# Tidying of unused names, the expert affinity-row broadcast helper and a conditional wait in the modulation matmuls

A Trainium2 kernel in raw Bass, reviewed for correctness before it was run.

## The reference

~~~python
import math
import jax, jax.numpy as jnp
from jax import lax
import numpy as np
D_MODEL = 1024
BATCH = 1
SEQ = 128
DEPTH = 2
DEC_BATCH = 1
DEC_SEQ = 1024
PAST_LEN = 128
GRID_W = 64
N_RET_LAYERS = (DEPTH + 1) // 2
N_ATT_LAYERS = DEPTH // 2
HY_W = D_MODEL // 2
HY_EMB = 33
HY_BANDS = (HY_EMB - 1) // 2
HY_FF = 64
HY_TARGET = 1e-2
HY_FAST = 0.3
HY_SLOW = 1.5
RET_W = D_MODEL // 2
RET_HEADS = 4
RET_HEAD_DIM = RET_W // RET_HEADS
RET_CHUNK = 128
DIFF_HEADS = 8
DIFF_HEAD_DIM = D_MODEL // (2 * DIFF_HEADS)
Q_BLOCK = 128
ROPE_BASE = 10000.0
N_EXPERTS = 16
EC_FACTOR = 2
EXPERT_FF = 1024
EVEN_IN = 3 * HY_W + 4 * RET_W
EPS = 1e-6
kernel_name = "hyena_retnet_diffattn_ec_diffusion_step"
def rms_norm(x, g):
    xf = x.astype(jnp.float32)
    y = xf * lax.rsqrt(jnp.mean(xf * xf, axis=-1, keepdims=True) + EPS)
    return (y * g).astype(x.dtype)
def ada_modulation(cond, w, b):
    m = jax.nn.silu(cond) @ w + b
    m = m.reshape(cond.shape[:-1] + (1, 6, D_MODEL))
    return [m[..., i, :] for i in range(6)]
def short_conv3(x, w, b):
    xp = jnp.pad(x, ((0, 0), (1, 1), (0, 0)))
    return xp[:, :-2] * w[0] + xp[:, 1:-1] * w[1] + xp[:, 2:] * w[2] + b
def hyena_filters(L, f1w, f1b, fr1, f2w, f2b, fr2, f3w):
    pos = jnp.arange(L, dtype=jnp.float32)
    t = pos / (L - 1)
    w = 2.0 * math.pi * pos / L
    f = jnp.linspace(1e-4, HY_BANDS - 1, HY_BANDS, dtype=jnp.float32)
    wf = w[:, None] * f[None, :]
    feat = jnp.concatenate([t[:, None], jnp.cos(wf), -jnp.sin(wf)], axis=-1)
    h = jnp.sin(fr1 * (feat @ f1w + f1b))
    h = jnp.sin(fr2 * (h @ f2w + f2b))
    h = (h @ f3w).astype(jnp.float32).reshape(L, 2, 2, HY_W)
    deltas = jnp.linspace(math.log(HY_TARGET) / HY_SLOW, math.log(HY_TARGET) / HY_FAST, HY_W, dtype=jnp.float32)
    window = jnp.exp(-t[:, None] * jnp.abs(deltas)[None, :])
    h = h * window[:, None, None, :]
    h = h / (jnp.sum(jnp.abs(h), axis=(0, 2), keepdims=True) + EPS)
    fwd, bwd = h[:, :, 0], h[:, :, 1]
    kern = jnp.concatenate([fwd, jnp.zeros((1, 2, HY_W), jnp.float32), bwd[1:][::-1]], axis=0)
    return jnp.transpose(kern, (1, 0, 2))
def long_conv(z, kern, bias):
    L = z.shape[1]
    zf = z.astype(jnp.float32)
    Z = jnp.fft.rfft(zf, n=2 * L, axis=1)
    K = jnp.fft.rfft(kern, n=2 * L, axis=0)
    y = jnp.fft.irfft(Z * K[None], n=2 * L, axis=1)[:, :L]
    return (y + zf * bias).astype(z.dtype)
def hyena(u, short_w, short_b, f1w, f1b, fr1, f2w, f2b, fr2, f3w, hbias):
    L = u.shape[1]
    u = short_conv3(u, short_w, short_b)
    v, x1, x2 = jnp.split(u, 3, axis=-1)
    kern = hyena_filters(L, f1w, f1b, fr1, f2w, f2b, fr2, f3w)
    z = long_conv(v, kern[0], hbias[0]) * x1
    z = long_conv(z, kern[1], hbias[1]) * x2
    return z
def retention_chunked(q, k, v, log_g, s0):
    B, L, H, _ = q.shape
    nc = L // RET_CHUNK
    def to_chunks(t):
        return t.reshape(B, nc, RET_CHUNK, H, t.shape[-1]).transpose(1, 0, 3, 2, 4)
    qc, kc, vc = to_chunks(q), to_chunks(k), to_chunks(v)
    i = jnp.arange(RET_CHUNK, dtype=jnp.float32)
    diff = i[:, None] - i[None, :]
    decay_mask = jnp.where(diff[None] >= 0, jnp.exp(log_g[:, None, None] * jnp.maximum(diff, 0.0)[None]), 0.0)
    q_decay = jnp.exp(log_g[:, None] * (i + 1.0))[..., None]
    k_decay = jnp.exp(log_g[:, None] * (RET_CHUNK - 1.0 - i))[..., None]
    chunk_decay = jnp.exp(log_g * RET_CHUNK)[:, None, None]
    def step(s, qkv):
        qi, ki, vi = qkv
        scores = jnp.einsum("bhid,bhjd->bhij", qi, ki) * decay_mask
        inner = jnp.einsum("bhij,bhjv->bhiv", scores, vi)
        cross = jnp.einsum("bhid,bhdv->bhiv", qi * q_decay, s)
        s_new = s * chunk_decay + jnp.einsum("bhjd,bhjv->bhdv", ki * k_decay, vi)
        return s_new, inner + cross
    s_fin, out = lax.scan(step, s0, (qc, kc, vc))
    out = out.transpose(1, 0, 3, 2, 4).reshape(B, L, H, -1)
    return out, s_fin
def head_group_norm(o):
    mu = jnp.mean(o, axis=-1, keepdims=True)
    var = jnp.mean(jnp.square(o - mu), axis=-1, keepdims=True)
    return (o - mu) * lax.rsqrt(var + EPS)
def even_mixer(h, s0, w_in, short_w, short_b, f1w, f1b, fr1, f2w, f2b, fr2, f3w, hbias, decay_logit, w_out):
    B, L, _ = h.shape
    proj = h @ w_in
    hy_in, q, k, v, g = jnp.split(proj, [3 * HY_W, 3 * HY_W + RET_W, 3 * HY_W + 2 * RET_W, 3 * HY_W + 3 * RET_W], axis=-1)
    y_hy = hyena(hy_in, short_w, short_b, f1w, f1b, fr1, f2w, f2b, fr2, f3w, hbias)
    def heads(t):
        return t.reshape(B, L, RET_HEADS, RET_HEAD_DIM).astype(jnp.float32)
    q, k, v = heads(q), heads(k) * (RET_HEAD_DIM ** -0.5), heads(v)
    log_g = jax.nn.log_sigmoid(decay_logit.astype(jnp.float32))
    o_f, s_f = retention_chunked(q, k, v, log_g[0], s0[:, 0])
    o_b, s_b = retention_chunked(q[:, ::-1], k[:, ::-1], v[:, ::-1], log_g[1], s0[:, 1])
    o = head_group_norm(o_f + o_b[:, ::-1])
    y_ret = (jax.nn.silu(g.astype(jnp.float32)) * o.reshape(B, L, RET_W)).astype(h.dtype)
    y = jnp.concatenate([y_hy, y_ret], axis=-1) @ w_out
    return y, jnp.stack([s_f, s_b], axis=1)
def axial_rope(x):
    L = x.shape[1]
    rows = L // GRID_W
    row = jnp.repeat(jnp.arange(rows, dtype=jnp.float32), GRID_W)
    col = jnp.tile(jnp.arange(GRID_W, dtype=jnp.float32), rows)
    half = x.shape[-1] // 2
    quarter = half // 2
    freqs = ROPE_BASE ** (-jnp.arange(quarter, dtype=jnp.float32) / quarter)
    def rot(xh, p):
        ang = p[:, None] * freqs[None, :]
        cos = jnp.cos(ang)[None, :, None, None, :]
        sin = jnp.sin(ang)[None, :, None, None, :]
        a, b = xh[..., :quarter].astype(jnp.float32), xh[..., quarter:].astype(jnp.float32)
        return jnp.concatenate([a * cos - b * sin, a * sin + b * cos], axis=-1)
    return jnp.concatenate([rot(x[..., :half], row), rot(x[..., half:], col)], axis=-1).astype(x.dtype)
def diff_project(h, w_in):
    B, L, _ = h.shape
    q, k, v = jnp.split(h @ w_in, 3, axis=-1)
    return (q.reshape(B, L, DIFF_HEADS, 2, DIFF_HEAD_DIM),
            k.reshape(B, L, DIFF_HEADS, 2, DIFF_HEAD_DIM),
            v.reshape(B, L, DIFF_HEADS, 2 * DIFF_HEAD_DIM))
def diff_attention(q, k, v, lam):
    B, Lq, H, _, d = q.shape
    nb = Lq // Q_BLOCK
    qb = q.reshape(B, nb, Q_BLOCK, H, 2, d).transpose(1, 0, 2, 3, 4, 5)
    scale = d ** -0.5
    def block(qi):
        s = jnp.einsum("bqhmd,bkhmd->bhmqk", qi, k).astype(jnp.float32) * scale
        p = jax.nn.softmax(s, axis=-1)
        a = p[:, :, 0] - lam * p[:, :, 1]
        return jnp.einsum("bhqk,bkhe->bqhe", a.astype(v.dtype), v)
    o = lax.map(block, qb)
    return o.transpose(1, 0, 2, 3, 4).reshape(B, Lq, H, 2 * d)
def diff_lambda(lq1, lk1, lq2, lk2, lam_init):
    return (jnp.exp(jnp.sum(lq1 * lk1).astype(jnp.float32))
            - jnp.exp(jnp.sum(lq2 * lk2).astype(jnp.float32)) + lam_init)
def diff_output(o, subln_g, lam_init, w_out):
    B, L = o.shape[:2]
    o = rms_norm(o, subln_g) * (1.0 - lam_init)
    return o.reshape(B, L, D_MODEL).astype(w_out.dtype) @ w_out
def odd_context(h, w_in, lam, lam_init, subln_g, w_out):
    B, L, _ = h.shape
    q, k, v = diff_project(h, w_in)
    o = diff_attention(q, k, v, lam)
    return diff_output(o, subln_g, lam_init, w_out), k.reshape(B, L, DIFF_HEADS, 2 * DIFF_HEAD_DIM), v
def odd_latent(h, ck, cv, w_in, lam, lam_init, subln_g, w_out):
    q, k, v = diff_project(h, w_in)
    q, k = axial_rope(q), axial_rope(k)
    B, Lc = ck.shape[:2]
    keys = jnp.concatenate([ck.reshape(B, Lc, DIFF_HEADS, 2, DIFF_HEAD_DIM).astype(k.dtype), k], axis=1)
    vals = jnp.concatenate([cv.astype(v.dtype), v], axis=1)
    o = diff_attention(q, keys, vals, lam)
    return diff_output(o, subln_g, lam_init, w_out)
def expert_choice_ffn(h, w_router, wg, wu, wd):
    N, D = h.shape
    cap = EC_FACTOR * N // N_EXPERTS
    aff = jax.nn.softmax((h @ w_router).astype(jnp.float32), axis=-1)
    gate, idx = lax.top_k(aff.T, cap)
    xs = h[idx]
    hid = jax.nn.silu(jnp.einsum("ecd,edf->ecf", xs, wg)) * jnp.einsum("ecd,edf->ecf", xs, wu)
    out = jnp.einsum("ecf,efd->ecd", hid, wd) * gate[..., None].astype(h.dtype)
    return jnp.zeros_like(h).at[idx.reshape(-1)].add(out.reshape(-1, D))
def setup_inputs(seed: int = 0) -> dict:
    key = jax.random.key(seed)
    ks = iter(jax.random.split(key, 48))
    def nrm(shape, scale):
        return jax.random.normal(next(ks), shape, jnp.float32) * scale
    D, R, A = D_MODEL, N_RET_LAYERS, N_ATT_LAYERS
    base_logit = jnp.asarray(np.log(2.0 ** (5 + np.arange(RET_HEADS)) - 1.0), jnp.float32)
    return {
        "x_prompt": nrm((BATCH, SEQ, D), 1.0),
        "x_sample": nrm((DEC_BATCH, DEC_SEQ, D), 1.0),
        "state_ret": nrm((DEC_BATCH, R, 2, RET_HEADS, RET_HEAD_DIM, RET_HEAD_DIM), 1.0),
        "cache_k": nrm((DEC_BATCH, A, PAST_LEN, DIFF_HEADS, 2 * DIFF_HEAD_DIM), 1.0),
        "cache_v": nrm((DEC_BATCH, A, PAST_LEN, DIFF_HEADS, 2 * DIFF_HEAD_DIM), 1.0),
        "c": nrm((DEC_BATCH, D), 1.0),
        "c_ctx": nrm((D,), 1.0),
        "w_mod": nrm((DEPTH, D, 6 * D), D ** -0.5),
        "b_mod": nrm((DEPTH, 6 * D), 0.01),
        "norm1_g": 1.0 + nrm((DEPTH, D), 0.05),
        "norm2_g": 1.0 + nrm((DEPTH, D), 0.05),
        "w_in_even": nrm((R, D, EVEN_IN), D ** -0.5),
        "hy_short_w": nrm((R, 3, 3 * HY_W), 3 ** -0.5),
        "hy_short_b": nrm((R, 3 * HY_W), 0.01),
        "hy_f1_w": nrm((R, HY_EMB, HY_FF), HY_EMB ** -0.5),
        "hy_f1_b": nrm((R, HY_FF), 0.01),
        "hy_freq1": 1.0 + nrm((R, HY_FF), 0.1),
        "hy_f2_w": nrm((R, HY_FF, HY_FF), HY_FF ** -0.5),
        "hy_f2_b": nrm((R, HY_FF), 0.01),
        "hy_freq2": 1.0 + nrm((R, HY_FF), 0.1),
        "hy_f3_w": nrm((R, HY_FF, 4 * HY_W), HY_FF ** -0.5),
        "hy_bias": nrm((R, 2, HY_W), 0.1),
        "ret_decay": base_logit + nrm((R, 2, RET_HEADS), 0.1),
        "w_out_even": nrm((R, D, D), D ** -0.5),
        "w_in_odd": nrm((A, D, 3 * D), D ** -0.5),
        "lam_q1": nrm((A, DIFF_HEAD_DIM), 0.1),
        "lam_k1": nrm((A, DIFF_HEAD_DIM), 0.1),
        "lam_q2": nrm((A, DIFF_HEAD_DIM), 0.1),
        "lam_k2": nrm((A, DIFF_HEAD_DIM), 0.1),
        "subln_g": 1.0 + nrm((A, 2 * DIFF_HEAD_DIM), 0.05),
        "w_out_odd": nrm((A, D, D), D ** -0.5),
        "moe_router": nrm((DEPTH, D, N_EXPERTS), D ** -0.5),
        "moe_wg": nrm((DEPTH, N_EXPERTS, D, EXPERT_FF), D ** -0.5),
        "moe_wu": nrm((DEPTH, N_EXPERTS, D, EXPERT_FF), D ** -0.5),
        "moe_wd": nrm((DEPTH, N_EXPERTS, EXPERT_FF, D), EXPERT_FF ** -0.5),
        "final_g": 1.0 + nrm((D,), 0.05),
    }
def reference(x_prompt, x_sample, state_ret, cache_k, cache_v, c, c_ctx, w_mod, b_mod, norm1_g, norm2_g,
              w_in_even, hy_short_w, hy_short_b, hy_f1_w, hy_f1_b, hy_freq1, hy_f2_w, hy_f2_b, hy_freq2,
              hy_f3_w, hy_bias, ret_decay, w_out_even, w_in_odd, lam_q1, lam_k1, lam_q2, lam_k2, subln_g,
              w_out_odd, moe_router, moe_wg, moe_wu, moe_wd, final_g):
    xp, xs = x_prompt, x_sample
    Bp, Lp, _ = xp.shape
    Bs, Ls, _ = xs.shape
    new_ret, new_k, new_v = [], [], []
    for l in range(DEPTH):
        sh1p, sc1p, g1p, sh2p, sc2p, g2p = ada_modulation(c_ctx, w_mod[l], b_mod[l])
        sh1s, sc1s, g1s, sh2s, sc2s, g2s = ada_modulation(c, w_mod[l], b_mod[l])
        hp = rms_norm(xp, norm1_g[l]) * (1.0 + sc1p) + sh1p
        hs = rms_norm(xs, norm1_g[l]) * (1.0 + sc1s) + sh1s
        i = l // 2
        if l % 2 == 0:
            params = (w_in_even[i], hy_short_w[i], hy_short_b[i], hy_f1_w[i], hy_f1_b[i], hy_freq1[i],
                      hy_f2_w[i], hy_f2_b[i], hy_freq2[i], hy_f3_w[i], hy_bias[i], ret_decay[i], w_out_even[i])
            s0 = jnp.zeros((Bp, 2, RET_HEADS, RET_HEAD_DIM, RET_HEAD_DIM), jnp.float32)
            yp, st = even_mixer(hp, s0, *params)
            ys, _ = even_mixer(hs, state_ret[:, i].astype(jnp.float32), *params)
            new_ret.append(st)
        else:
            lam_init = 0.8 - 0.6 * math.exp(-0.3 * l)
            lam = diff_lambda(lam_q1[i], lam_k1[i], lam_q2[i], lam_k2[i], lam_init)
            yp, kc, vc = odd_context(hp, w_in_odd[i], lam, lam_init, subln_g[i], w_out_odd[i])
            ys = odd_latent(hs, cache_k[:, i], cache_v[:, i], w_in_odd[i], lam, lam_init, subln_g[i], w_out_odd[i])
            new_k.append(kc)
            new_v.append(vc)
        xp = xp + g1p * yp
        xs = xs + g1s * ys
        hp = rms_norm(xp, norm2_g[l]) * (1.0 + sc2p) + sh2p
        hs = rms_norm(xs, norm2_g[l]) * (1.0 + sc2s) + sh2s
        fp = expert_choice_ffn(hp.reshape(Bp * Lp, D_MODEL), moe_router[l], moe_wg[l], moe_wu[l], moe_wd[l])
        fs = expert_choice_ffn(hs.reshape(Bs * Ls, D_MODEL), moe_router[l], moe_wg[l], moe_wu[l], moe_wd[l])
        xp = xp + g2p * fp.reshape(Bp, Lp, D_MODEL)
        xs = xs + g2s * fs.reshape(Bs, Ls, D_MODEL)
    y_prompt = rms_norm(xp, final_g)
    y_sample = rms_norm(xs, final_g)
    new_state_ret = jnp.stack(new_ret, axis=1)
    new_cache_k = jnp.stack(new_k, axis=1)
    new_cache_v = jnp.stack(new_v, axis=1)
    return (y_prompt, y_sample, new_state_ret, new_cache_k, new_cache_v)
_drawn_inputs = setup_inputs
def setup_inputs(seed=0):
    import zlib
    import numpy as np
    out = dict(_drawn_inputs(seed))
    spreads = {}
    factors = {'hy_short_b': 32.587,
     'hy_f1_b': 18.616,
     'hy_freq1': 2.994,
     'hy_f2_b': 33.571,
     'hy_freq2': 12.779,
     'lam_k1': 8.0,
     'subln_g': 2.736}
    for name, (base, spread) in spreads.items():
        noise = np.random.default_rng([zlib.crc32(name.encode()), seed]).standard_normal(out[name].shape)
        drawn = base * np.exp(spread * noise) if base else spread * noise
        out[name] = __import__('jax').numpy.asarray(drawn.astype(out[name].dtype))
    for name, factor in factors.items():
        out[name] = (out[name] * factor).astype(out[name].dtype)
    return out
~~~

## The kernel before

This version passed the check below.

Parts that the change does not touch are left out, as marked.

~~~python
from contextlib import ExitStack
import math
import numpy as np
import concourse.bass as bass
from concourse import mybir
ALU = mybir.AluOpType
ACT = mybir.ActivationFunctionType
AX = mybir.AxisListType
F32 = mybir.dt.float32
I32 = mybir.dt.int32
U32 = mybir.dt.uint32
P = 128
D = 1024
DK = D // P
LAT, CTX = 1024, 128
NT = LAT + CTX
T = NT // P
HW = 512
RH = 4
AH = 8
NE = 16
CAPL, CAPC = 2 * LAT // NE, 2 * CTX // NE
CAP = CAPL + CAPC
EPS = 1e-6
NS = 4
U = 4096
LAM_INIT = 0.8 - 0.6 * math.exp(-0.3)
SCRATCH = 2048
MAGIC = 12582912.0
def tables():
    def order(L):
        return np.concatenate([np.arange(0, L, 2), np.arange(1, L, 2)])
    t = {}
    n = order(LAT).astype(np.float64)
    w = 2 * np.pi * (np.arange(512) + 0.5) / (2 * LAT)
    for name, f in (("cos", np.cos), ("sin", np.sin)):
        m = f(n[:, None] * w[None, :])
        t["fwd_" + name] = m.reshape(8, P, 512).transpose(1, 0, 2)
        t["inv_" + name] = (m.T / LAT).reshape(4, P, LAT).transpose(1, 0, 2)
    nc_ = np.arange(CTX, dtype=np.float64)
    wc = 2 * np.pi * (np.arange(CTX) + 0.5) / (2 * CTX)
    a = nc_[:, None] * wc[None, :]
    t["ctx_dft"] = np.stack([np.cos(a), np.sin(a), np.cos(a).T / CTX, np.sin(a).T / CTX], 1)
    feats, wins = [], []
    for L in (LAT, CTX):
        pos = np.arange(L, dtype=np.float32)
        tt = pos / np.float32(L - 1)
        ww = np.float32(2.0 * math.pi) * pos / np.float32(L)
        f = np.linspace(1e-4, 15, 16, dtype=np.float32)
        wf = ww[:, None] * f[None, :]
        ft = np.concatenate([tt[:, None], np.cos(wf), -np.sin(wf)], -1)
        dl = np.linspace(math.log(1e-2) / 1.5, math.log(1e-2) / 0.3, HW, dtype=np.float32)
        wn = np.exp(-tt[:, None] * np.abs(dl)[None, :])
        o = order(L) if L == LAT else np.arange(L)
        feats.append(ft[o])
        wins.append(wn[o])
    t["feat"] = np.concatenate(feats, 0).T
    t["window"] = np.concatenate(wins, 0).reshape(T, P, HW).transpose(1, 0, 2)
    i = np.arange(P, dtype=np.float64)
    dji = i[None, :] - i[:, None]
    t["decay"] = np.stack([np.maximum(dji, 0), np.maximum(-dji, 0), dji >= 0, dji <= 0,
                           np.broadcast_to(i[None, :] + 1, (P, P)), np.broadcast_to(P - i[None, :], (P, P))], 1)
    small = np.zeros((P, 16))
    small[:, 0] = P - 1 - i
    small[:, 1] = i
    small[:, 12] = i % 32 == 0
    small[:, 13] = i % 32 == 1
    small[:, 2:11] = i[:, None] + P * np.arange(T)[None, :]
    t["small"] = small
    t["ident"] = np.eye(P)
    t["pick"] = i[:, None] % 32 == np.arange(NE)[None, :]
    t["lower"] = (dji < 0)
    t["iota"] = np.broadcast_to(i[None, :], (P, P))
    fr = (10000.0 ** (-np.arange(16, dtype=np.float32) / np.float32(16))).astype(np.float32)
    tok = np.arange(LAT)
    d = np.arange(P) % 64
    where = np.where((d // 32)[:, None] == 0, (tok // 64)[None, :], (tok % 64)[None, :]).astype(np.float32)
    ang = where * fr[d % 16][:, None]
    sign = np.where((d % 32) < 16, -1.0, 1.0)[:, None]
# ... lines 80 to 87 left out
def build(nc, a, out, tab):
    with ExitStack() as ctx:
        def sb(name, shape, dt=F32):
            return ctx.enter_context(nc.sbuf_tensor(name, shape, dt))
# ... lines 92 to 108 left out
        def s(name):
            name = common(name)[0]
            if name not in made:
                made[name] = ctx.enter_context(nc.semaphore(name))
# ... lines 113 to 142 left out
        ps = ctx.enter_context(nc.psum_tensor("ps", [P, 8, 512], F32))
        def bank(b, n=1):
            return ps[:, b:b + n, :].rearrange("p b n -> p (b n)")
        xd = nc.dram_tensor("x_res", [NT, D], F32, kind="Internal").ap()
        xn_d = nc.dram_tensor("x_normed", [NT, D], F32, kind="Internal").ap()
        ud = nc.dram_tensor("hy_u", [12, P, NT], F32, kind="Internal").ap()
        kd = nc.dram_tensor("hy_spec", [2, 2, P, U], F32, kind="Internal").ap()
        kcd = nc.dram_tensor("hy_spec_ctx", [P, 2, 2, HW], F32, kind="Internal").ap()
        aftd = nc.dram_tensor("aff_t", [NE, NT], F32, kind="Internal").ap()
# ... lines 152 to 160 left out
        for o in range(2):
            hy_units.append([unit(tab["fwd0"]), unit(tab["fwd1"]),
                             unit(kd[o, 0], ("f.spec_out", 16 * 4 * (o + 1))), unit(kd[o, 1], None),
                             unit(tab["inv0"]), unit(tab["inv1"])])
        oute_units = w_units(a["w_out_even"][0], [0, 512])
        exp_units = {}
        def expert_src(l, e, j):
            w = a[("moe_wg", "moe_wu", "moe_wg", "moe_wu", "moe_wd", "moe_wd")[j]]
            c = (0, 0, 512, 512, 0, 512)[j]
            return w[l, e, :, c:c + 512]
        exp_units[0] = len(units)
        units += [None] * (6 * NE)
        odd_units = w_units(a["w_in_odd"][0], range(0, 3072, 512))
        outo_units = w_units(a["w_out_odd"][0], [0, 512])
        exp_units[1] = len(units)
        units += [None] * (6 * NE)
        def slot(n):
            return ring[:, n % NS, :]
        def landed(eng, n, more=0):
            eng.wait_ge(*at(f"slot{n % NS}_landed", 16 * (n // NS + 1) + more))
        def free(ins, n):
            ins.then_inc(s(f"slot{n % NS}_free"), 1)
        hTv = hT[:, :].rearrange("p (k t) -> p k t", k=DK)
        yTv = yT[:, :].rearrange("p (k t) -> p k t", k=DK)
        X = big[:, 0:T * D].rearrange("p (t d) -> p t d", t=T)
        XN = big[:, T * D:2 * T * D].rearrange("p (t d) -> p t d", t=T)
        FH = big[:, 0:9216].rearrange("p (t d c) -> p t d c", t=T, d=2)
        FS = big[:, 9216:18432].rearrange("p (t d c) -> p t d c", t=T, d=2)
        fwd_c = hT[:, 0:4096].rearrange("p (t k) -> p t k", t=8)
        fwd_s = hT[:, 4096:8192].rearrange("p (t k) -> p t k", t=8)
        facc = hT[:, 8192:9216].rearrange("p (g c) -> p g c", g=2)
        win = yT[:, 0:4608].rearrange("p (t c) -> p t c", t=T)
        featT = yT[0:33, 4608:4608 + NT]
        harg = yT[0:64, 5760:5760 + NT]
        hrnd = yT[0:64, 6912:6912 + NT]
        h2T = yT[0:64, 8064:8064 + NT]
        f1w = big[0:33, 256:320]
        f2w = big[0:64, 320:384]
        fstage = big[:, 0:4096].rearrange("p (b f c) -> p b f c", b=2, f=4)
        fstagec = big[:, 4096:5120].rearrange("p (f c) -> p f c", f=2)
        ftmp = big[:, 5120:7168].rearrange("p (f c) -> p f c", f=4)
        f3w = misc[0:64, :]
        habs = [big[:, 9216 + 512 * i:9728 + 512 * i] for i in range(2)]
        mrow = [yT[:, 4608 + 512 * i:5120 + 512 * i] for i in range(2)]
        qT = big[:, 0:4608].rearrange("p (h t) -> p h t", h=4)
        kT = big[:, 4608:9216].rearrange("p (h t) -> p h t", h=4)
        vtok = big[:, 9216:13824].rearrange("p (t c) -> p t c", t=T)
        gtok = big[:, 13824:18432].rearrange("p (t c) -> p t c", t=T)
        ktok = hT[:, 0:4608].rearrange("p (t c) -> p t c", t=T)
        sbwd = hT[:, 4608:8704].rearrange("p (c n) -> p c n", c=8)
        sfwd = hT[:, 8704:9216]
        raw = [yT[:, i * NT:(i + 1) * NT] for i in range(2)]
        ubuf = [yT[:, (2 + i) * NT:(3 + i) * NT] for i in range(2)]
        rtab = yT[:, 6912:7680].rearrange("p (a n) -> p a n", a=6)
        lamv = yT[:, 7680:7936].rearrange("p (a n) -> p a n", a=4)
        rarg = yT[:, 5760:6272]
        rmask = misc[:, 0:512]
        qdec = misc[:, 512:1536].rearrange("p (d n) -> p d n", d=2)
        sm = [yT[:, i * 512:(i + 1) * 512] for i in range(2)]
        qfb = [yT[:, i:i + 1024].rearrange("p (d n) -> p d n", d=2) for i in (1024, 3072)]
        vdec = yT[:, 2048:3072].rearrange("p (d n) -> p d n", d=2)
        sctx = yT[:, 3072:4096].rearrange("p (d n) -> p d n", d=2)
        bnb = yT[:, 4096:4312].rearrange("p (j c) -> p j c", c=6)
        zT = [big[:, i * 4608:(i + 1) * 4608].rearrange("p (c t) -> p c t", c=4) for i in range(3)]
        vt = big[:, 13824:18432].rearrange("p (t c) -> p t c", t=T)
        spec = hT[:, 0:8192].rearrange("p (k f c) -> p k f c", k=4, f=4)
        specc = hT[:, 8192:9216].rearrange("p (f c) -> p f c", f=2)
        xh = yT[:, 0:2048].rearrange("p (f c) -> p f c", f=4)
        xq = yT[:, 2048:4096].rearrange("p (f c) -> p f c", f=4)
        ht = yT[:, 4096:4608]
        kctx = misc[:, :].rearrange("p (o f c) -> p o f c", o=2, f=2)
        grow = misc[:, :].rearrange("p (g d) -> p g d", g=2)
        kTa = big[:, 0:9216].rearrange("p (h t) -> p h t", h=AH)
        va = big[:, 9216:18432].rearrange("p (t d) -> p t d", t=T)
        qTa = yTv
        cosT = misc[:, 0:1024]
        sinT = misc[:, 1024:2048]
        eb = hT[:, 0:4608].rearrange("p (b m k) -> p b m k", b=2, m=2)
        aT = hT[:, 4608:5760]
        oh = hT[:, 5760:6912].rearrange("p (t d) -> p t d", t=T)
        cv = hT[:, 6912:7936]
        ckT = hT[:, 7936:8960].rearrange("p (h t) -> p h t", h=AH)
        ohs = [oh, misc[:, 0:1152].rearrange("p (t d) -> p t d", t=T)]
        qz = misc[:, 1152:1664].rearrange("p (b m t) -> p b m t", b=2, m=2)
        junk2 = misc[:, 1664:1792]
        ckrow = misc[:, 0:1024]
        xs = [big[:, i * D:(i + 1) * D] for i in range(2)]
        xsc = [big[0:CAPC, (2 + i) * D:(3 + i) * D] for i in range(2)]
        xsT = [big[:, 4096 + i * 1152:4096 + (i + 1) * 1152].rearrange("p (k c) -> p k c", k=8) for i in range(2)]
        hid = big[:, 6400:7552].rearrange("p (k c) -> p k c", k=8)
        sg = [big[:, 7552 + i * CAP:7552 + (i + 1) * CAP] for i in range(3)]
        outT = big[:, 8064:9216].rearrange("p (k c) -> p k c", k=8)
        orow = [big[:, 9216 + i * D:9216 + (i + 1) * D] for i in range(2)]
        orowc = [big[0:CAPC, 11264 + i * D:11264 + (i + 1) * D] for i in range(2)]
        bc = [big[:, 13312 + i * NT:13312 + (i + 1) * NT] for i in range(2)]
        onehot = big[:, 15616:16768].rearrange("p (t n) -> p t n", t=T)
        junk = big[:, 16768:17920]
        aff = yT[:, 0:144].rearrange("p (t e) -> p t e", t=T)
        affm = yT[:, 144:288].rearrange("p (t e) -> p t e", t=T)
        affT = yT[0:NE, 512:512 + NT]
        tg = yT[:, 1664:1664 + 36].rearrange("p (b t c) -> p b t c", b=2, t=T)
        cnt = yT[:, 1700:1727].rearrange("p (t c) -> p t c", t=T)
        rank = yT[:, 1727:1736]
        rowmax = yT[:, 1736:1754].rearrange("p (c t) -> p c t", c=2)
        gate = yT[:, 1754:1762].rearrange("p (b c) -> p b c", b=2)
        idx = yT[:, 1762:1770].bitcast(U32).rearrange("p (b c) -> p b c", b=2)
        lower = yT[:, 1792:1920]
        iota = yT[:, 1920:2048]
        rw = yT[:, 2048:2176]
        pick = yT[:, 2176:2192]
        lpart = yT[:, 2304:2304 + NT]
        by_three = ((0, 1, 2), (3, 4, 5), (6, 7, 8))
        at_first = ((6, 7, 8), (0, 1, 2), (3, 4, 5))
        mods = iter(range(len(mod_units)))
        start_plan = []
        for i in range(2):
            start_plan += [("sine", i, 0), ("mod", next(mods), 0)]
        for o in range(2):
            for j in range(2 * T):
                start_plan.append(("tap", o, j))
                if j % 3 == 2:
                    start_plan.append(("mod", next(mods), 0))
            start_plan.append(("sum", o, 0))
            for j in range(9):
                start_plan.append(("dft", o, j))
                if j % 4 < (3, 2)[o] and j < 8:
                    start_plan.append(("mod", next(mods), 0))
        assert next(mods, None) is None
        even_jobs = ([(even_units[0], "T", c) for c in range(4)] + [(even_units[1], "T", c) for c in range(4)]
                     + [(even_units[2], "N", t) for t in range(T)] + [(even_units[3], "N", t) for t in range(T)]
                     + [(even_units[4 + c // 4], "T", c % 4) for c in range(12)])
        odd_jobs = ([(odd_units[c // 4], "T", c % 4) for c in range(16)]
                    + [(odd_units[4 + u], "N", t) for u in range(2) for t in range(T)])
        steps = [(h, q) for h in range(AH) for q in range(T)]
        head_step = 2
        tev_of, head_tev, tot = [], [], 0
        for h, q in steps:
            tot += 3 if q < 8 else 1
            tev_of.append(tot)
# ... lines 300 to 376 left out
        def _(pool):
# ... lines 378 to 389 left out
                    ld(X[:, t, :], src, f"x{t}.landed")
            for o in range(2):
                if o == 1:
                    pool.wait_ge(*at("f.fold", 2))
                    load_x(a["x_sample"][0], a["x_prompt"][0], (8, 7))
                for kt in range(4):
                    pool.wait_ge(*at("f.spec", 9 * o + 2 * kt + 2))
                    pool.dma_start(kd[o, kt // 2, :, (kt % 2) * 2048:(kt % 2 + 1) * 2048],
                                   fstage[:, kt % 2].rearrange("p f c -> p (f c)")).then_inc(s("f.spec_out"), 16)
                    pool.wait_ge(*at("f.spec_out", 16 * (4 * o + kt + 1)))
                pool.wait_ge(*at("f.spec", 9 * (o + 1)))
                pool.dma_start(kcd[:, o, :, :], fstagec).then_inc(s("f.specc_out"), 16)
                if o == 1:
                    load_x(a["x_sample"][0], a["x_prompt"][0], (6, 5, 0, 1, 2, 3))
                pool.wait_ge(*at("f.specc_out", 16 * (o + 1)))
            load_x(a["x_sample"][0], a["x_prompt"][0], (4,))
            ld(rtab, tab["decay"], "r.tab")
            ld(dk[:, 0:1, :], a["ret_decay"].rearrange("o d h -> o (d h)").partition_broadcast(P), "r.tab")
            for i, name in enumerate(("lam_q1", "lam_k1", "lam_q2", "lam_k2")):
                ld(lamv[:, i:i + 1, :], a[name].partition_broadcast(P), "r.tab")
            for j in range(12):
                pool.wait_ge(*at("p.u", j + 1))
                pool.dma_start(ud[j], ubuf[j % 2]).then_inc(s(f"p.u_out{j % 2}"), 16)
            for b in range(2):
                pool.wait_ge(*at(f"p.u_out{b}", 16 * 6))
            pool.wait_ge(*at("p.ev", 4 + 4 + 9 + 9 + 12))
            pool.wait_ge(*at("p.mm", 4 + 4 + 9 + 9 + 12))
            for d, dst in ((0, sfwd), (1, sbwd[:, 7, :])):
                ld(dst.rearrange("p (h n) -> p h n", h=RH),
                   a["state_ret"][0, 0, d].rearrange("h p n -> p h n"), "r.s0")
            pool.wait_ge(*at("r.st", 9))
            for d in range(2):
                pool.dma_start(out[2][0, 0, d].rearrange("h p n -> p h n"),
                               sctx[:, d, :].rearrange("p (h n) -> p h n", h=RH)).then_inc(s("r.sctx_out"), 16)
            pool.wait_ge(*at("r.o", T))
            for i in range(3):
                if i == 2:
                    pool.wait_ge(*at("r.otev", T))
                ld(zT[i], ud[4 * i:4 * i + 4].rearrange("c p t -> p c t"), f"h.u{i}")
            ld(kctx, kcd, "h.kctx")
            def after_mixer(l):
                pool.wait_ge(*at(f"m{l}.big_free", 1))
                if l == 0:
                    load_x(a["x_sample"][0], a["x_prompt"][0])
                else:
                    load_x(xd, xd[LAT:NT, :])
                for tiles in by_three:
                    for t in tiles:
                        pool.wait_ge(*at(f"o{l}.x", 2 * (t + 1)))
                        pool.dma_start(xd[t * P:(t + 1) * P, :], X[:, t, :]).then_inc(s(f"o{l}.x_out"), 16)
                    if tiles[0] == 6:
                        pool.wait_ge(*at(f"o{l}.mm", 18))
                        m = f"e{l}."
                        ld(rw.rearrange("p (k e) -> p k e", k=DK),
                           a["moe_router"][l].rearrange("(k p) e -> p k e", p=P), m + "tab")
                        ld(pick, tab["pick"], m + "tab")
                        ld(lower, tab["lower"], m + "tab")
                        ld(iota, tab["iota"], m + "tab")
                    for t in tiles:
                        pool.wait_ge(*at(f"n2{l}.xn", t + 1))
                        pool.dma_start(xn_d[t * P:(t + 1) * P, :], XN[:, t, :]).then_inc(s(f"o{l}.xn_out"), 16)
            def experts(l):
                m = f"e{l}."
                pool.wait_ge(*at(f"o{l}.x_out", 16 * T))
                pool.wait_ge(*at(f"o{l}.xn_out", 16 * T))
                pool.wait_ge(*at(m + "affT", 3))
                pool.dma_start(aftd, affT).then_inc(s(m + "aft_out"), 16)
                pool.wait_ge(*at(m + "aft_out", 16))
                def broadcast(e, ee):
                    pool.dma_start(bc[ee].rearrange("p (o t) -> p o t", o=1), aftd[e:e + 1, :].partition_broadcast(P) if isinstance(e, int)
                                   else aftd[bass.ds(e, 1), :].partition_broadcast(P)).then_inc(s(m + f"bc{ee}"), 16)
                def gather(ee):
                    pool.sem_inc(s("e.pool_turn"), 1)
                    pool.indirect_dma_start(
                        out=xs[ee], out_offset=None, in_=xn_d,
                        in_offset=bass.IndirectOffsetOnAxis(ap=idx[:, ee, 0:1], axis=0)).then_inc(s(m + f"xs{ee}"), 16)
                    pool.indirect_dma_start(
                        out=xsc[ee], out_offset=None, in_=xn_d,
                        in_offset=bass.IndirectOffsetOnAxis(ap=idx[0:CAPC, ee, 1:2], axis=0)).then_inc(s(m + f"xs{ee}"), 16)
                broadcast(0, 0)
                broadcast(1, 1)
                pool.wait_ge(*at(m + "idx", 2))
                gather(0)
                def pair(i, last):
                    for ee in range(2):
                        if not last:
                            pool.wait_ge(*at(m + "ranked", 2 * i + ee + 1))
                            broadcast(2 * i + ee + 2, ee)
                        if not (last and ee):
                            pool.wait_ge(*at(m + "idx", 4 * i + 2 * ee + 4))
                            gather(1 - ee)
                        pool.wait_ge(*at(m + "rows", 4 * i + 2 * ee + 2))
                        pool.sem_inc(s("e.pool_turn"), 1)
                        pool.indirect_dma_start(
                            out=xd, out_offset=bass.IndirectOffsetOnAxis(ap=idx[:, ee, 0:1], axis=0), in_=orow[ee],
                            in_offset=None, compute_op=ALU.add).then_inc(s(m + "added"), 16)
                        pool.indirect_dma_start(
                            out=xd, out_offset=bass.IndirectOffsetOnAxis(ap=idx[0:CAPC, ee, 1:2], axis=0),
                            in_=orowc[ee], in_offset=None, compute_op=ALU.add).then_inc(s(m + "added"), 16)
                        pool.wait_ge(*at(m + "added", 64 * i + 32 * ee + 32))
                        pool.sem_inc(s(m + "scattered"), 1)
                each_expert_pair(pool, [], [], pair)
            after_mixer(0)
            experts(0)
            load_x(xd, xd[LAT:NT, :])
            ld(misc[:, 0:2048].rearrange("p (a n) -> p a n", a=2), tab["rope"], "a.rope")
            def queries(n):
                h, q = steps[n]
                if n >= 2:
                    pool.wait_ge(*at("a.s", 2 * n - 2))
                for m in range(2):
                    r = slice(64 * m, 64 * m + 64)
                    i = nc.gpsimd.tensor_copy(qz[r, n % 2, m, :], qTa[r, h, q * P:(q + 1) * P])
                i.then_inc(s("a.qz"), 1)
            pool.wait_ge(*at("q.rope", 16))
            ld(ckrow, a["cache_k"][0, 0].rearrange("t h d -> t (h d)"), "a.ck")
            nc.gpsimd.memset(qz, 0.0).then_inc(s("a.qz0"), 1)
            pool.wait_ge(*at("a.qz0", 1))
            queries(0)
            queries(1)
            pool.wait_ge(*at("q.mm", 34))
            ld(cv, a["cache_v"][0, 0].rearrange("t h d -> t (h d)"), "a.cv")
            pool.wait_ge(*at("a.kctx", 2))
            pool.dma_start(out[3][0, 0].rearrange("t h d -> t (h d)"), eb[:, 1, 0, 0:1024]).then_inc(s("a.kctx_out"), 16)
            pool.wait_ge(*at("q.ev", 34))
            pool.dma_start(out[4][0, 0].rearrange("t h d -> t (h d)"), va[:, 8, :]).then_inc(s("out"), 16)
            pool.wait_ge(*at("a.kctx_out", 16))
            for n in range(2, len(steps)):
                queries(n)
            after_mixer(1)
            experts(1)
            ld(misc[:, 0:1024].rearrange("p (o d) -> p o d", o=1),
               a["final_g"].rearrange("(o d) -> o d", o=1).partition_broadcast(P), "z.g")
            load_x(xd, xd[LAT:NT, :])
            for t in range(T):
                pool.wait_ge(*at("z.y", t + 1))
                dst = out[1][0, t * P:(t + 1) * P, :] if t < 8 else out[0][0]
                pool.dma_start(dst, XN[:, t, :]).then_inc(s("out"), 16)
            pool.wait_ge(*at("r.sctx_out", 32))
            pool.wait_ge(*at("out", 16 + 16 * T))
        @block.tensor
        def _(pe):
            pe.sem_inc(s("e.to"), ahead["e.to"])
            mm = nc.tensor.matmul
            tr = nc.tensor.transpose
            pe.wait_ge(*at("c.rows", 16 * 9))
            pe.wait_ge(*at("c.ident", 16))
            tr(ps[:, 0, 0:P], big[:, 0:P], ident[:, :]).then_inc(s("c.colT"), 1)
            tr(ps[:, 1, 0:73], big[0:73, P:2 * P], ident[0:73, 0:73]).then_inc(s("c.colT"), 1)
            pe.wait_ge(*at("c.cols", 2))
            pe.wait_ge(*at("f.in", 16 * 8))
            def sine_layer(n):
                if n:
                    pe.wait_ge(*at("f.sin", n))
                w, src = ((f1w, featT), (f2w, harg))[n]
                for g in range(3):
                    i = mm(ps[0:64, 3 * n + g, 0:384], w, src[:, g * 384:(g + 1) * 384], start=True, stop=True)
                i.then_inc(s("f.h12"), 1)
            pe.wait_ge(*at("c.scond", 1))
            pe.wait_ge(*at("c.small", 32))
            pe.wait_ge(*at("mod.zero", 1))
            sel = small[:, 12:14].rearrange("p (o c) -> p o c", o=1).to_broadcast([P, 48, 2])
            def mod_rows(n):
                landed(pe, mod_units[n])
                pe.wait_ge(*at("mod.rowev", n)) if n else None
                w = slot(mod_units[n]).rearrange("p (k n) -> p k n", k=DK)
                for k in range(DK):
                    g = k % 4
                    i = mm(ps[32 * g:32 * g + 2, 6, :], scond[:, k, :], w[:, k, :],
                           start=k < 4, stop=k >= 4, tile_position=(0, 32 * g))
                i.then_inc(s("mod.rows"), 1)
            def mod_cols(n):
                pe.wait_ge(*at("mod.rowev", n + 1))
                if n:
                    pe.wait_ge(*at("mod.colev", n))
                for j in range(4):
                    i = mm(ps[:, 7, 96 * j:96 * j + 96], mrow[n % 2][:, j * P:(j + 1) * P], sel, start=True, stop=True)
                i.then_inc(s("mod.cols"), 1)
            for kind, o, j in start_plan:
                if kind == "sine":
                    sine_layer(o)
                elif kind == "tap":
                    if j == 0 and o == 0:
                        pe.wait_ge(*at("f.sin", 2))
                    if j >= 4 or o:
                        pe.wait_ge(*at("f.taps", max(18 * o + j - 3, 18 * o)))
                    if o and j == 0:
                        pe.wait_ge(*at("f.spec", 9))
                    t, d = j // 2, j % 2
                    mm(ps[:, j % 4, :], h2T[:, t * P:(t + 1) * P], f3w[:, (2 * o + d) * HW:(2 * o + d + 1) * HW],
                       start=True, stop=True).then_inc(s("f.h3"), 1)
                elif kind == "mod":
                    if o:
                        mod_cols(o - 1)
                    mod_rows(o)
                elif kind == "sum":
                    pe.wait_ge(*at("f.acc", 18 * (o + 1)))
                    for g in range(2):
                        i = mm(ps[:, 4 + g, :], ones, facc[:, g, :], start=True, stop=True)
                    i.then_inc(s("f.sum"), 1)
                    pe.wait_ge(*at("f.fold", o + 1))
                else:
                    if j == 0 and o == 0:
                        pe.wait_ge(*at("f.dft", 32))
                    if j >= 3:
                        pe.wait_ge(*at("f.spec", 9 * o + j - 2))
                    b = 2 * (j % 3)
                    kt, f = j // 2, j % 2
                    for half in range(2):
                        if j == 8:
                            i = mm(ps[:, b + half, :], cdft[:, half, :], FS[:, 8, half, :], start=True, stop=True)
                            continue
                        for n in range(4):
                            i = mm(ps[:, b + half, :], (fwd_c, fwd_s)[f][:, 4 * half + n, kt * P:(kt + 1) * P],
                                   FS[:, 4 * half + n, f, :], start=n == 0, stop=n == 3)
                    i.then_inc(s("f.dftmm"), 1)
            mod_cols(len(mod_units) - 1)
            def norm(p, groups=by_three):
                for j, t in enumerate(sum(groups, ())):
                    pe.wait_ge(*at(p + "xn", j + 1))
                    if j >= 4:
                        pe.wait_ge(*at(p + "evA", j - 3))
                        pe.wait_ge(*at(p + "evD", j - 3))
                    for c in range(DK):
                        i = tr(ps[:, 2 * (j % 4) + c // 4, (c % 4) * P:(c % 4 + 1) * P],
                               XN[:, t, c * P:(c + 1) * P], ident[:, :])
                        if c % 4 == 3:
                            i.then_inc(s(p + ("tA", "tD")[c // 4]), 1)
                pe.wait_ge(*at(p + "evA", T))
                pe.wait_ge(*at(p + "evD", T))
            def project(p, jobs):
                for j, (n, kind, c) in enumerate(jobs):
                    landed(pe, n)
                    if j >= 2:
# ... lines 624 to 964 left out
            pe.wait_ge(*at("f.spec", 18))
            pe.wait_ge(*at("mod.colev", len(mod_units)))
            norm("n10.", at_first)
            project("p.", even_jobs)
# ... lines 969 to 980 left out
        def _(act):
            act.sem_inc(s("e.dn"), ahead["e.dn"])
            A = nc.scalar.activation
# ... lines 984 to 988 left out
            for kind, o, j in start_plan:
# ... lines 990 to 992 left out
                elif kind == "tap":
# ... lines 994 to 996 left out
                    A(habs[j % 2], FH[:, j // 2, j % 2, :], ACT.Abs).then_inc(s("f.abs"), 1)
                elif kind == "mod":
                    act.wait_ge(*at("mod.rows", o + 1))
                    give_back(mod_units[o])
                    if o >= 2:
                        act.wait_ge(*at("mod.cols", o - 1))
                    A(mrow[o % 2], ps[:, 6, :], ACT.Copy).then_inc(s("mod.rowev"), 1)
            def norm(p, l, n, x_ready, groups=by_three):
                def columns(js):
                    for j in js:
                        t = groups[j // 3][j % 3]
                        act.wait_ge(*at(p + "tA", j + 1))
                        g = int(t == 8)
                        for c in range(4):
                            i = A(hTv[:, c, t * P:(t + 1) * P], ps[:, 2 * (j % 4), c * P:(c + 1) * P], ACT.Identity,
# ... lines 1012 to 1198 left out
        def _(dve):
# ... lines 1200 to 1204 left out
            ms(ones, 1.0).then_inc(s("f.ones"), 1)
            ms(ps[:, 6, :], 0.0).then_inc(s("mod.zero"), 1)
            dve.wait_ge(*at("c.colT", 2))
            cp(colA[:, :], ps[:, 0, 0:P]).then_inc(s("c.cols"), 1)
# ... lines 1209 to 1220 left out
            def add_taps(o, j):
                dve.wait_ge(*at("f.abs", 18 * o + j + 1))
                g = int(j >= 16)
                tt(facc[:, g, :], habs[j % 2], facc[:, g, :], ALU.add).then_inc(s("f.acc"), 1)
                dve.wait_ge(*at("f.acc", 18 * o + j + 1))
# ... lines 1226 to 1228 left out
            def mod_columns(n):
                l, u = n // 12, n % 12
                dve.wait_ge(*at("mod.cols", n + 1))
                bm = colA[:, 48 * l + 4 * u:48 * l + 4 * u + 4].rearrange("p (j o) -> p j o", o=1)
                tt(modc[:, l, 4 * u:4 * u + 4, :], ps[:, 7, 0:384].rearrange("p (j c) -> p j c", j=4)[:, :, 0:2],
                   bm.to_broadcast([P, 4, 2]), ALU.add).then_inc(s("mod.colev"), 1)
            for kind, o, j in start_plan:
                if kind == "sine":
                    sine_layer(o)
                elif kind == "mod":
                    if o:
                        mod_columns(o - 1)
# ... lines 1241 to 1281 left out
            mod_columns(len(mod_units) - 1)
            dve.wait_ge(*at("mod.colev", len(mod_units)))
            for l in range(2):
                for i in range(2):
# ... lines 1286 to 1298 left out
            def norm(p, l, n, groups=by_three, begin=0):
                def columns(js):
                    for j in js:
                        t = groups[j // 3][j % 3]
                        dve.wait_ge(*at(p + "tD", j + 1))
                        g = int(t == 8)
                        for c in range(4, 8):
                            i = ts(hTv[:, c, t * P:(t + 1) * P], ps[:, 2 * (j % 4) + 1, (c - 4) * P:(c - 3) * P],
# ... lines 1307 to 1436 left out
            def hyena():
                dve.wait_ge(*at("h.kctx", 16))
                dve.wait_ge(*at("r.sctx_out", 32))
                for o in range(2):
# ... lines 1441 to 1454 left out
                    for kt in range(4):
# ... lines 1456 to 1462 left out
                        K = slot(n).rearrange("p (b q f c) -> p b q f c", b=2, q=2, f=2)[:, kt % 2]
# ... lines 1464 to 1487 left out
            def out_project(l):
                p = f"o{l}."
                dve.wait_ge(*at(p + "gev", 4))
                for t in range(T):
                    g = int(t == 8)
                    dve.wait_ge(*at(f"x{t}.landed", 16 * (2 + 2 * l)))
                    for half in range(2):
# ... lines 1495 to 1500 left out
            def experts(l, per):
# ... lines 1502 to 1518 left out
                def column(b, e):
                    src = aff[:, :, e:e + 1] if isinstance(e, int) else aff[:, :, bass.ds(e, 1)]
                    ch(cp(tg[:, b, :, 1:2], src))
                def rank_tile(b, t):
# ... lines 1523 to 1525 left out
                    if t0 > lo:
                        ch.raised(ts(junk[:, 0:t0 - lo], bc[b][:, lo:t0], mine, 0.0, ALU.is_ge, ALU.add,
                                     accum_out=cnt[:, t, 0:1]))
                    ch.raised(ts(junk[:, t0 - lo:hi - lo], bc[b][:, t0:hi], mine, 0.0, ALU.is_gt, ALU.add,
                                 accum_out=cnt[:, t, 1:2]))
                    ch(stt(junk[:, LAT:LAT + P], bc[b][:, t0:t0 + P], mine, lower, ALU.is_equal, ALU.mult,
                           accum_out=cnt[:, t, 2:3]))
                def finish_rank(n):
# ... lines 1534 to 1560 left out
                def pair(i, last):
                    for ee in range(2):
                        more = not (last and ee)
                        b = 1 - ee
                        if more:
                            dve.wait_ge(*at(m + f"bc{b}", 16 * i + 16 * (1 + ee)))
                            column(b, 2 * i + ee + 1)
                        for f in range(8):
# ... lines 1569 to 1674 left out
_OUTS = [(1, CTX, D), (1, LAT, D), (1, 1, 2, RH, P, P), (1, 1, CTX, AH, P), (1, 1, CTX, AH, P)]
def kernel(**inputs):
# ... lines 1677 to 1680 left out
    for name, v in inputs.items():
        arrays["in_" + name] = np.ascontiguousarray(v)
        a[name] = nc.dram_tensor("in_" + name, v.shape, F32, kind="ExternalInput").ap()
    for name, v in tables().items():
        arrays["tab_" + name] = v
        tab[name] = nc.dram_tensor("tab_" + name, v.shape, F32, kind="ExternalInput").ap()
    out = [nc.dram_tensor(f"out_{i}", shape, F32, kind="ExternalOutput").ap() for i, shape in enumerate(_OUTS)]
# ... lines 1688 to 1691 left out
~~~

## The change

The change is a readability pass over the hand-synchronised kernel. It drops a dtype alias and an SBUF view that are no longer wanted. It splits the long expression that broadcasts one expert's affinity row into two statements, and it turns a conditional expression used for its side effect into a plain `if`. The instruction streams, the semaphore counts and the memory layout are meant to stay as they were.

~~~diff
--- before.py
+++ after.py
@@ -6,9 +6,8 @@
 ALU = mybir.AluOpType
 ACT = mybir.ActivationFunctionType
 AX = mybir.AxisListType
 F32 = mybir.dt.float32
-I32 = mybir.dt.int32
 U32 = mybir.dt.uint32
 P = 128
 D = 1024
 DK = D // P
@@ -226,9 +225,8 @@
         spec = hT[:, 0:8192].rearrange("p (k f c) -> p k f c", k=4, f=4)
         specc = hT[:, 8192:9216].rearrange("p (f c) -> p f c", f=2)
         xh = yT[:, 0:2048].rearrange("p (f c) -> p f c", f=4)
         xq = yT[:, 2048:4096].rearrange("p (f c) -> p f c", f=4)
-        ht = yT[:, 4096:4608]
         kctx = misc[:, :].rearrange("p (o f c) -> p o f c", o=2, f=2)
         grow = misc[:, :].rearrange("p (g d) -> p g d", g=2)
         kTa = big[:, 0:9216].rearrange("p (h t) -> p h t", h=AH)
         va = big[:, 9216:18432].rearrange("p (t d) -> p t d", t=T)
@@ -455,10 +453,11 @@
                 pool.wait_ge(*at(m + "affT", 3))
                 pool.dma_start(aftd, affT).then_inc(s(m + "aft_out"), 16)
                 pool.wait_ge(*at(m + "aft_out", 16))
                 def broadcast(e, ee):
-                    pool.dma_start(bc[ee].rearrange("p (o t) -> p o t", o=1), aftd[e:e + 1, :].partition_broadcast(P) if isinstance(e, int)
-                                   else aftd[bass.ds(e, 1), :].partition_broadcast(P)).then_inc(s(m + f"bc{ee}"), 16)
+                    row = aftd[e:e + 1, :] if isinstance(e, int) else aftd[bass.ds(e, 1), :]
+                    pool.dma_start(bc[ee].rearrange("p (o t) -> p o t", o=1), row.partition_broadcast(P)
+                                   ).then_inc(s(m + f"bc{ee}"), 16)
                 def gather(ee):
                     pool.sem_inc(s("e.pool_turn"), 1)
                     pool.indirect_dma_start(
                         out=xs[ee], out_offset=None, in_=xn_d,
@@ -550,9 +549,10 @@
             pe.wait_ge(*at("mod.zero", 1))
             sel = small[:, 12:14].rearrange("p (o c) -> p o c", o=1).to_broadcast([P, 48, 2])
             def mod_rows(n):
                 landed(pe, mod_units[n])
-                pe.wait_ge(*at("mod.rowev", n)) if n else None
+                if n:
+                    pe.wait_ge(*at("mod.rowev", n))
                 w = slot(mod_units[n]).rearrange("p (k n) -> p k n", k=DK)
                 for k in range(DK):
                     g = k % 4
                     i = mm(ps[32 * g:32 * g + 2, 6, :], scond[:, k, :], w[:, k, :],
~~~

## The check

The check is the build for the chip, then a run in the instruction-level simulator with its race detector on. The run must end, and the outputs must be finite and agree with the reference within bounds. The ways it can end:

A. it passes
B. a data race: two accesses to the same memory (SBUF, PSUM or DRAM) that nothing orders, a PSUM bank conflict among them
C. a semaphore race: a wait that different increments can meet, or an increment or clear that is not ordered with a wait and can change what the wait sees
D. deadlock or hang: instructions wait on each other for ever, whether the build finds the cycle, the simulator stops, or the run times out
E. NaN or inf turns up in an output or on the way
F. wrong values: finite, but they differ from the reference by more than the check allows
G. a read of memory that was never written or still holds another tile's data, or an access out of bounds
H. the build refuses the kernel: no space, an operand or instruction that the hardware rules do not allow, or a check of the builder such as low-precision accumulation
I. the chip stops the program with an error

## The review, before the run

The version before passed, so the question is whether any of the four edits changes an emitted instruction, a semaphore value or a Python name that is still needed.

**Removed view `ht`.** `ht = yT[:, 4096:4608]` is a slice of an existing tensor. Creating it allocates nothing and emits nothing, so dropping it moves no other buffer. Its columns are covered by `bnb`, `win` and `ubuf` in other phases, and those views are defined independently. The only risk is a remaining reader, which would raise a NameError while the kernel is built. No shown line uses `ht`; `hT`, `hTv`, `h2T` and `xh` are different names. Hyena code is the natural user, and much of it is left out (around 1441-1487 on DVE, and within 624-964). The parts left out are said to be untouched by the change. The removal is consistent with a name that nothing reads. This is the place that deserves the least trust.

**Removed alias `I32`.** The same reasoning applies. The shown index view uses `bitcast(U32)`, and the DRAM tensors, the PSUM tensor and the `sb` default all use `F32`. No shown line needs `I32`.

**`broadcast(e, ee)`.** Before, each arm of the conditional expression ended in `.partition_broadcast(P)`. Now `row` picks the slice and the call applies it once.
- Both arms give a `[1, NT]` row. The broadcast source and the destination `bc[ee].rearrange("p (o t) -> p o t", o=1)` keep their shapes.
- The parenthesis on the continuation line closes `dma_start`, so `.then_inc(s(m + f"bc{ee}"), 16)` still attaches to the DMA.
- `row` is local to the function and is used at once, so no closure sees a stale value.
- The runtime index still goes through `bass.ds(e, 1)`.

**Counts on `bc0` and `bc1`.** The prologue gives 16 to each. Trip i adds 16 to `bc0` (expert 2i+2) and 16 to `bc1` (expert 2i+3).
- DVE at `ee=0` waits `bc1` ≥ 16i+16, which is expert 2i+1.
- DVE at `ee=1` waits `bc0` ≥ 16i+32, which is expert 2i+2.
- On the last pair, i=7, `bc1` needs 128. The prologue plus seven trips supplies 8×16 = 128.
- The highest expert broadcast is 2·6+1+2 = 15, inside the 16 rows of `aftd`.

Reuse of `bc[ee]` is still held by the wait on `ranked` ≥ 2i+ee+1. The DRAM round trip is still held by `aft_out` ≥ 16.

**`mod_rows(n)`.** `pe.wait_ge(...) if n else None` already issued the wait only for nonzero n. The `if` block does the same, before the matmuls into bank 6. For n=0 neither form calls `at`, so no semaphore is created or looked up differently.

The plan holds 2 modulation steps beside the sine layers, 12 beside the taps, and 6+4 beside the DFT steps. That is 24, matching 2 layers × 12 units. ACT raises `mod.rowev` once per unit after `mod.rows` ≥ o+1. PE's wait for n before unit n therefore keeps bank 6 safe from overwrite while ACT reads it.

`mod_cols` keeps its own wait of n+1 and its `mod.colev` wait. The indentation leaves `w = slot(...)` and the matmul loop outside the `if`, so unit 0 still runs.

**Checked and found unchanged:**
- The `start=k < 4, stop=k >= 4` flags and the tile positions of the modulation matmuls.
- The `ring` slot waits through `landed` and their release through `give_back`.
- The gather order on `xn_d`, the scatter order on `xd`, and the `e.pool_turn` increments.
- Every table, shape and dtype.
- Numerics: no arithmetic instruction differs, so the values should be those of the passing version.

All suspicions close except a hidden use of a deleted name, which would stop construction. Nothing shown supports one.

Chances: A 96%, B 0.5%, C 0.5%, D 0.5%, E 0.2%, F 0.5%, G 0.3%, H 1.3%, I 0.2%.

Forecast: A.

## The result

The version passed the check.

## Which parts matter

Each of these was run through the same check:

- the change without its part at lines 10 to 10 (from `I32 = mybir.dt.int32`) of the kernel before: passed the check
- the change without its part at lines 459 to 460 (from `pool.dma_start(bc[ee].rearrange("p (o t) -> p o t", o=1), aftd[e:e + 1`) of the kernel before: passed the check
- the change without its part at lines 554 to 554 (from `pe.wait_ge(*at("mod.rowev", n)) if n else None`) of the kernel before: passed the check

## Why

The version holds because, as the lines read, none of the four edits alters an emitted instruction or a wait's value. The whole change passed. So did the change without the `I32` removal, without the `broadcast` rewrite and without the `mod_rows` rewrite, so none of those three edits is needed to make the others work.

**Removed names.** `I32 = mybir.dt.int32` and `ht = yT[:, 4096:4608]` only bind names. The second is a slice of a tensor that exists anyway, so deleting it moves no buffer. The danger was a reader of `ht` in the code left out, which would raise a NameError while the kernel is built. The build of the whole change went through, so no path run while building needs either deleted binding. A version that keeps only `ht` was not run, but the pass of the whole change settles the question without it.

**The row broadcast.** The old expression put `.partition_broadcast(P)` in each arm of the conditional. The new code picks `row = aftd[e:e + 1, :] if isinstance(e, int) else aftd[bass.ds(e, 1), :]` and then applies `row.partition_broadcast(P)` once, so both arms are broadcast. Written inline with neither the intermediate name nor parentheses around the conditional, the method would have bound to the `else` arm alone. The calls `broadcast(0, 0)` and `broadcast(1, 1)` would then have had a one-row source for a destination of 128 partitions (not run).

The continuation line closes `dma_start(` before `.then_inc(s(m + f"bc{ee}"), 16)`, so the increment still belongs to the DMA. The counts are unchanged. Each of `bc0` and `bc1` gets 16 before the pairs and 16 in each pair except the last. With eight pairs that is 128.
- DVE's highest shown wait on `bc1` is 16·7+16 = 128, in the last pair at `ee=0`.
- Its highest shown wait on `bc0` is 16·6+32 = 128, in pair `i=6` at `ee=1`.

Without the increment, DVE's waits on `bc0` and `bc1` could not have been met (not run). The overwrite of `bc[ee]` is still held by `pool.wait_ge(*at(m + "ranked", 2 * i + ee + 1))`, and the read of `aftd` by the wait on `aft_out`.

**The conditional wait.** `pe.wait_ge(*at("mod.rowev", n)) if n else None` is an expression statement that issues the wait only for nonzero `n`, and the `if n:` block does the same. The slip to fear is indentation. Had `w = slot(...)` moved under the `if`, unit 0 would have had no `w` when the matmul loop ran (not run).

Bank 6 is written by PE and read by ACT in `A(mrow[o % 2], ps[:, 6, :], ACT.Copy).then_inc(s("mod.rowev"), 1)`. PE must not start unit n until unit n−1 has been copied out, that is until `mod.rowev` reaches n. This wait is doubled. The "mod" branch calls `mod_cols(o - 1)` before `mod_rows(o)`, and `mod_cols` waits `at("mod.rowev", n + 1)`, which is the same value o on the same engine. Even a lost wait here should have left bank 6 ordered (not run).

**Not settled.** No listing of the emitted instructions is shown, so identity of the streams rests on reading and on the passes. The slips named above were not run.

## On a chip

The simulator pass says nothing of a run on a chip, and no such run is shown. By the code the change emits nothing new, so it adds no chip question to those of the earlier version. One of those is the PE write and ACT read of PSUM bank 6: the Trainium skill's page "PSUM — Partial Sum Buffer" says that an overlap of two engines on one bank and quadrant is a hardware error, and here the two are kept apart by ACT's wait on `mod.rows` before it reads and by PE's `mod.rowev` waits before it writes the next unit.

## The review in hindsight

The forecast was right. The deciding step was to ask of each edit whether it "changes an emitted instruction, a semaphore value or a Python name that is still needed", and then to close the two rewrites by their lines. It saw that both broadcast arms had ended in `.partition_broadcast(P)`, that the parenthesis kept `.then_inc` on the DMA, and that `w = slot(...)` stayed outside the `if`. It named a hidden reader of `ht` as the remaining risk, and the successful build closed it.

One point was looser than it could be. The review credits the wait in `mod_rows` with keeping bank 6 safe and says of the other that "`mod_cols` keeps its own wait of n+1", without joining the two. Put together, `mod_cols(o - 1)` waits for `mod.rowev` ≥ o just before `mod_rows(o)` on the same engine, so the edited wait is a second guard. That would have lowered the risk of this edit still further.

## What to carry to other kernels

In a readability change to a hand-synchronised kernel, check each edit for three things: whether a deleted name still has a reader, whether a method call or `.then_inc` still binds to the same object, and whether the block's indentation keeps the same statements unconditional. A view that slices an existing tensor allocates nothing, so what to look for at its removal is a remaining reader of the name, in code not shown as well. Then recount the semaphores that the rewritten lines touch, and look for an earlier wait on the same semaphore and value by the same engine before judging how much a wait carries.
